# A change to a kernel

A Trainium2 kernel in Tile. Each change is traced through the code before it is run; then its result is given, and at the end why.

## The inputs

From the reference program:

~~~python
D_MODEL = 1024
BATCH = 1
SEQ = 256
DEPTH = 2
PLE_DIM = 256
NSA_HEADS = 8
NSA_HEAD_DIM = 64
NSA_GROUPS = 2
NSA_Q_PER_GROUP = NSA_HEADS // NSA_GROUPS
CMP_BLOCK = 32
CMP_STRIDE = 16
CMP_HIDDEN = 4 * NSA_HEAD_DIM
SLC_BLOCK = 64
N_SELECT = 16
WINDOW = 512
Q_BLOCK = 128
RET_HEADS = 4
RET_HEAD_DIM = 128
RET_CHUNK = 128
ROPE_BASE = 10000.0
D_FF = 4 * D_MODEL
EPS = 1e-6
MASK_VALUE = -1e30
FORCE_SCORE = 1e4
NSA_Q_W = NSA_HEADS * NSA_HEAD_DIM
NSA_KV_W = NSA_GROUPS * NSA_HEAD_DIM
NSA_GATE_W = 3 * NSA_HEADS
RET_W = RET_HEADS * RET_HEAD_DIM
IN_SPLITS = (NSA_Q_W, NSA_KV_W, NSA_KV_W, NSA_KV_W, NSA_KV_W, NSA_KV_W, NSA_KV_W, NSA_GATE_W,
             RET_W, RET_W, RET_W, RET_W, D_MODEL, D_MODEL)
D_IN = sum(IN_SPLITS)
N_META = 16
BLOCK = 128
PAD = BLOCK - N_META
ROPE_THETA = 10000.0
NORM_EPS = 1e-6
MASK_VALUE_2 = -1e30
MLA_HEADS = 8
MLA_Q_LORA = 256
MLA_KV_LORA = 128
MLA_NOPE = 64
MLA_ROPE = 32
MLA_V = 64
MLA_QK = MLA_NOPE + MLA_ROPE
SB_HEADS = 8
def setup_inputs(seed=0):
    out = dict(first_inputs(seed))
    for name, value in second_inputs(seed + 1).items():
        if name != "x":
            out[name + "_2"] = value
    return out
def setup_inputs(seed=0):
    import zlib
    import numpy as np
    out = dict(_drawn_inputs(seed))
    spreads = {}
    factors = {'nsa_q_norm': 4.635,
     'nsa_k_norm': 4.069,
     'cmp_pos_k': 8.0,
     'cmp_pos_v': 3.13,
     'norm_ple': 3.335,
     'ln1_g_2': 6.541,
     'mla_cq_norm_g_2': 8.0,
     'mla_ckv_norm_g_2': 8.0,
     'mla_q_norm_g_2': 8.0,
     'mla_k_norm_g_2': 8.0,
     'diff_q_norm_g_2': 8.0,
     'diff_k_norm_g_2': 8.0,
     'diff_lambda_2': 8.0,
     'diff_out_norm_g_2': 8.0,
     'gate_b_2': 8.0,
     'ln2_g_2': 3.762}
    for name, (base, spread) in spreads.items():
        noise = np.random.default_rng([zlib.crc32(name.encode()), seed]).standard_normal(out[name].shape)
        drawn = base * np.exp(spread * noise) if base else spread * noise
        out[name] = __import__('jax').numpy.asarray(drawn.astype(out[name].dtype))
    for name, factor in factors.items():
        out[name] = (out[name] * factor).astype(out[name].dtype)
    return out
~~~

## The kernel

This version passes the check below. Parts that the changes do not touch are left out, as marked.

~~~python
import math
from contextlib import ExitStack, nullcontext
import numpy as np
import concourse.bass as bass
import concourse.tile as tile
from concourse import mybir
F32 = mybir.dt.float32
F32R = mybir.dt.float32r
AF = mybir.ActivationFunctionType
ALU = mybir.AluOpType
AX = mybir.AxisListType
PSUM = bass.MemoryType.PSUM
P = 128
D = 1024
S = 256
T2 = 272
NM = 16
EPS = 1e-6
NEG = -1e30
def constants():
    f = np.float32
    parts, where, at = [], {}, 0
# ... lines 23 to 49 left out
    sc = 128.0 ** -0.5
# ... lines 51 to 61 left out
    for nm, half, d in (("d", 32, 64), ("m", 16, 32)):
        iv = np.exp(f(-math.log(10000.0)) * (f(2.0) * np.arange(half, dtype=f) / f(d))).astype(f)
        a = (p2[:, None] * iv[None, :]).astype(f)
        for fn, g in (("cos", np.cos), ("sin", np.sin)):
# ... lines 66 to 86 left out
class Null:
    def __getattr__(self, n):
        return self
    def __call__(self, *a, **k):
        return self
    def __getitem__(self, i):
        return self
    def __enter__(self):
        return self
    def __exit__(self, *a):
        return False
# ... lines 98 to 119 left out
    for _ in gen:
# ... lines 121 to 125 left out
RAW, HILO = 3, 4
# ... lines 127 to 129 left out
class Kernel:
    def __init__(self, tc, A, C, out, ctx, plan=None, n1=0, dbg=None):
        self.dry = plan is None
        self.n1 = n1
        self.plan = [] if self.dry else plan
        self.A, self.out, self.dbg = A, out, dbg or {}
        self.tc, self.nc = tc, tc.nc
        self.wi = self.wdone_ = self.nsplit = self.ndma = 0
        self.raws, self.tiles = {}, {}
# ... lines 139 to 145 left out
        self.ps = pool("ps", 2, space=PSUM)
        self.cons = self.cp.tile([P, CONST.shape[1] - N1], F32, name="cons")
        self.ident = self.c("ident")
# ... lines 149 to 151 left out
    def c(self, name, rows=P):
        o, n = CAT[name]
        return self.cons1[:rows, o:o + n] if o < N1 else self.cons[:rows, o - N1:o - N1 + n]
    def acc(self, name="acc"):
        return self.ps.tile([P, 512], F32, name=name, tag="acc", bufs=4)
    def pt(self, name="pt"):
        return self.ps.tile([P, 512], F32, name=name, tag="t", bufs=2)
    def sx(self, name="sx"):
        return self.ps.tile([P, 512], F32, name=name, tag="s", bufs=2)
    def tt(self, out, a, b, op):
        self.nc.vector.tensor_tensor(out, a, b, op)
    def split(self, hi, lo, src, scale=None):
        nc = self.nc
        if scale is None:
            nc.scalar.copy(hi, src)
            return nc.vector.tensor_tensor(lo, src, hi.bitcast(F32), ALU.subtract)
        nc.scalar.mul(hi, src, scale)
        return nc.vector.scalar_tensor_tensor(lo, src, scale, hi.bitcast(F32), ALU.mult, ALU.subtract)
    def small(self, n, name="sm"):
        return self.hp.tile([P, 16], F32, name=name, tag="sm", bufs=24)[:, :n]
    def rsqrt(self, ss, p, n, mul, add, out=None):
        nc = self.nc
        v = self.small(n)[:p]
        r = self.small(n)[:p] if out is None else out
        nc.vector.tensor_scalar(v, ss, mul, add, ALU.mult, ALU.add)
        nc.gpsimd.tensor_tensor(r, v, self.half[:p, :n], ALU.pow)
        return r
    def act_tables(self, k):
        if self.dry:
            return Null()
        return self.nc.scalar.add_instruction(mybir.InstLoadActFuncSet(
            name=self.nc.get_next_instruction_name(), engine=mybir.EngineType.Activation, act_func_set_id=k, ins=[], outs=[]))
    def mm3(self, out, l, r, start, stop):
        mm = self.nc.tensor.matmul
        mm(out, l[0], r[0], start=start, stop=False)
        mm(out, l[0], r[1], start=False, stop=False)
        mm(out, l[1], r[0], start=False, stop=stop)
    def behind(self):
# ... lines 190 to 196 stand in the diff
        else:
            raw = self.wp.tile([P, 1024], F32, name="raw", tag="raw", bufs=RAW)
        self.nc.sync.dma_start(raw[:, :a * n].rearrange("p (a n) -> p a n", n=n), src)
        self.raws[j] = raw
# ... lines 201 to 208 stand in the diff
            lo = self.ap.tile([P, 1024], F32R, name="wlo", tag=f"wlox{e}")
        else:
            hi = self.wp.tile([P, 1024], F32R, name="whi", tag="whi", bufs=HILO)
            lo = self.wp.tile([P, 1024], F32R, name="wlo", tag="wlo", bufs=HILO)
        m = a * n
        self.last = self.split(hi[:, :m], lo[:, :m], raw[:, :m])
        v = lambda t: t[:, :m].rearrange("p (a n) -> p a n", n=n)
        self.tiles[j] = (v(hi), v(lo))
        self.nsplit += 1
    def ahead(self):
        return self.wdone_ + HILO - 1 + (XHILO if self.wdone_ + HILO + XHILO <= self.n1 else 0)
    def pump(self, upto):
        n = len(self.plan)
        while self.nsplit < min(upto, n):
            if self.ndma <= self.nsplit:
                self.wdma()
# ... lines 225 to 236 stand in the diff
    def wdone(self):
        self.wdone_ += 1
        if not self.dry:
            self.pump(self.ahead())
    def tick(self):
        if self.pend and self.pend[0][0] <= 0:
            self.pend.pop(0)[1]()
        self.pend = [(n - 1, f) for n, f in self.pend]
    def flush(self):
        while self.pend:
            self.pend.pop(0)[1]()
    def cols(self, name, i, c0, n, act, evict, lead=False, nk=8, bank=None):
        bank = bank or self.acc
        ps = [bank(), bank()]
        ld = lambda u: self.wload(lambda A: A[name][i][u * 256:(u + 1) * 256, c0:c0 + n].rearrange("(a p) n -> p a n", p=P), 2, n)
# ... lines 252 to 257 left out
        if lead:
            ws = []
            for u in range(nu):
                ws.append(ld(u))
                go(u, ws[u], 0)
# ... lines 263 to 266 left out
            for u in range(nu):
                go(u, ws[u], 1)
                self.wdone()
# ... lines 270 to 282 left out
        ps = {}
# ... lines 284 to 340 left out
    def gains(self, names):
# ... lines 342 to 344 left out
        at = 0
        for nm, w in names:
# ... lines 347 to 350 left out
        pt = self.pt()
        nc.tensor.transpose(pt[:, :n], rows[:n], self.ident[:n, :n])
        nc.vector.tensor_copy(g, pt[:, :n])
        at = 0
        for nm, w in names:
# ... lines 356 to 358 left out
    def put_T(self, src, t, c, dst, scale=None, raw=None):
        pt = self.pt() if t == 0 or raw is None else self.sx()
# ... lines 361 to 371 left out
    def gained(self, x, t, c, g, dst, raw=None):
# ... lines 373 to 387 left out
        for n, src, m in (("rh", "r", 0.5), ("ev", "v", EPS), ("ev64", "v", 64 * EPS), ("vp", "v", 1.0 / P)):
# ... lines 389 to 431 left out
    def heads_rstd(self, src, n, d, mul, add, out=None):
# ... lines 433 to 438 left out
    def block1(self, i, x, h, st, consts, before_gate, finish):
        nc, A, ap, sp = self.nc, self.A, self.ap, self.sp
        T = range(2)
        gq = sp.tile([P, 1], F32, name="gq", tag="gq")
        gk = sp.tile([P, 1], F32, name="gk", tag="gk")
        for t_, nm in ((gq, "nsa_q_norm"), (gk, "nsa_k_norm")):
# ... lines 445 to 447 left out
        for o, nm in ((0, "cmp_pos_k"), (1, "cmp_pos_v")):
# ... lines 449 to 452 left out
        for nm in "kv":
# ... lines 454 to 463 left out
        V = [ap.tile([P, 2, P], F32, name=f"vnsa{t}", tag=f"vnsa{t}") for t in T]
# ... lines 465 to 505 left out
        def ev_rg(t, ps):
            th = sp.tile([P, 512], F32, name="th", tag="A", bufs=2)
            nc.scalar.activation(th, ps, AF.Tanh, scale=st[t]["rh"])
# ... lines 509 to 511 left out
        def ev_m(a, c):
            def ev(t, ps):
# ... lines 514 to 516 left out
                nc.scalar.activation(d[:, c * 512:(c + 1) * 512], ps, AF.Tanh, scale=st[t]["rh"])
# ... lines 518 to 522 left out
        for t in T:
            for a, nm in enumerate(("rcos", "rsin")):
                nc.gpsimd.tensor_scalar(crt[t][:, a], self.c(nm)[:, t * 64:(t + 1) * 64], st[t]["r"], None, ALU.mult)
        fill1 = chain(cg(0, 512, ev_q), cg(1024, 280, ev_w))
        fill2 = chain(cg(1304, 512, rope_ev("q")), cg(1816, 512, rope_ev("k")), cg(2328, 512,
                      lambda t, ps: nc.scalar.mul(rv[t], ps, st[t]["r"])), cg(2840, 512, ev_rg))
        fill3 = chain(*[cg(3352 + D + c * 512, 512, ev_m(1, c)) for c in T])
        fill4 = chain(*[cg(3352 + c * 512, 512, ev_m(0, c)) for c in T])
        kvT = ap.tile([P, 4, S], F32, name="kvT", tag="kvT")
        qT = ap.tile([P, 4, S], F32, name="qT", tag="qT")
        kT = ap.tile([P, 2, 2, S], F32, name="kT", tag="kT")
        cm = {}
        def kv_prep():
            yield 2.0
            for t in T:
                pt = self.pt()
                for a in range(4):
                    nc.tensor.transpose(pt[:, a * P:(a + 1) * P], kvd[t][:, a].rearrange("p b d -> p (b d)"), self.ident)
# ... lines 541 to 548 stand in the diff
                    kv5 = kvT[pr, 2 * o:2 * o + 2].rearrange("p g (n j two) -> p g n j two", n=16, two=2)
                    for jh in range(2):
                        for gg in range(2):
                            nc.vector.tensor_tensor(
# ... lines 553 to 560 stand in the diff
            yield 3.0
            for t in T:
                pt = self.pt()
                for a in range(4):
                    nc.tensor.transpose(pt[:, a * P:(a + 1) * P], kn[t][:, a].rearrange("p b d -> p (b d)"), self.ident)
                nc.scalar.mul(kT[:, :, :, t * P:(t + 1) * P], pt.rearrange("p (b g n) -> p b g n", b=2, g=2), gk)
                pt = self.sx()
                for a in range(4):
                    nc.tensor.transpose(pt[:, a * P:(a + 1) * P], qn[t][:, a * P:(a + 1) * P], self.ident)
# ... lines 570 to 605 stand in the diff
                for a in range(2):
                    nc.tensor.matmul(pc[:32, o * 64:(o + 1) * 64], yT[:, o, a * 32:(a + 1) * 32], w2s[o][:, a], start=a == 0, stop=a == 1)
            vc = sp.tile([32, 64], F32, name="vc", tag="vc", bufs=1)
            nc.scalar.copy(vc, pc[:32, 64:128])
            s = sp.tile([32, 64], F32, name="sqc", tag="sqc", bufs=1)
            ss = self.small(1)[:32]
            nc.scalar.activation(s, pc[:32, :64], AF.Square, accum_out=ss)
            r = self.rsqrt(ss, 32, 1, 1.0 / 64, EPS)
# ... lines 614 to 617 left out
            nc.tensor.transpose(pt[:, :32], kd.rearrange("p a d -> p (a d)"), self.ident[:32, :32])
# ... lines 619 to 621 left out
            for j in range(2):
                pr = slice(j * 64, j * 64 + 64)
                nc.scalar.mul(kcT[pr, :, j * 16:(j + 1) * 16], pt[pr, :32].rearrange("p (g n) -> p g n", g=2), gk[pr])
# ... lines 625 to 627 left out
            cm["kcT"], cm["vb"] = kcT, vb
            yield 2.6
            PcT = sp.tile([P, S], F32, name="PcT", tag="PcT", bufs=1)
            es = []
            for t in T:
                sx = self.sx()[:, :P]
                for hp in range(4):
                    nc.tensor.matmul(sx[:, hp * 32:(hp + 1) * 32], qT[:, hp, t * P:(t + 1) * P], kcT[:, hp // 2], start=True, stop=True)
                e = sp.tile([P, 8, 16], F32, name="ce", tag="ce")
                m = self.small(8)
                bc = lambda a: a.unsqueeze(2).to_broadcast([P, 8, 16])
                bh = lambda nm, n: self.c(nm)[:, t * 16:(t + 1) * 16].unsqueeze(1).to_broadcast([P, n, 16])
                self.tt(e, sx.rearrange("p (h n) -> p h n", h=8), bh("cadd", 8), ALU.add)
                self.tt(e, e, bc(rq[t]), ALU.mult)
                nc.vector.tensor_reduce(m, e, axis=AX.X, op=ALU.max)
# ... lines 643 to 646 left out
                s_ = self.small(8)
# ... lines 648 to 661 left out
        def retention():
# ... lines 663 to 676 left out
            for t in T:
                sx = self.sx()
# ... lines 679 to 690 left out
            ys = []
            for t in T:
                sx = self.sx()
# ... lines 694 to 696 left out
                src = sx.rearrange("p (h e) -> p h e", h=4)
                if t:
                    self.tt(y, px.rearrange("p (h e) -> p h e", h=4), self.c("xi").unsqueeze(2).to_broadcast([P, 4, P]), ALU.mult)
                    self.tt(y, y, src, ALU.add)
                    src = y
# ... lines 702 to 714 left out
        def nsa(ya):
            Ps, PTs, stt = {}, {}, {}
            def s_stage(c, t):
                g = c // 2
                K = P * (t + 1)
                sxs = [self.sx() for _ in range(2)]
                for j in range(2):
                    pr = slice(j * 64, j * 64 + 64)
# ... lines 723 to 730 left out
                s_ = self.small(16)
# ... lines 732 to 741 left out
                for j in range(2):
                    for br in range(2):
                        k = 2 * j + br
                        nc.scalar.activation(pe[j][:, br], pe[j][:, br], AF.Exp, bias=nm[:, k:k + 1], scale=rqc[:, j:j + 1],
                                             accum_out=sm[:, k:k + 1])
                Ps[c, t], stt[c, t] = pe, s_
            def n_stage(c):
                for t in T:
                    s_ = stt.pop((c, t))
# ... lines 751 to 762 left out
            def t_stage(c):
# ... lines 764 to 778 left out
                e1 = sp.tile([P, 4, P], F32, name="e1p", tag="e1p", bufs=2)
                nc.vector.tensor_copy(e1, p1.rearrange("p (b n) -> p b n", b=4))
                PTs[c] = (e0, e1)
            def v_stage(c):
                po = self.acc("po")
                e0, e1 = PTs.pop(c)
                g = c // 2
                gs = slice(g * 64, g * 64 + 64)
# ... lines 787 to 863 left out
        drain(self.ff("", i, h2, slice(0, S), ev2, sp))
# ... lines 865 to 874 left out
        ps = [self.acc("pa")[:wd[m], :n] for m in range(2)]
# ... lines 876 to 906 left out
    def col_sums(self, acc, tiles, mul, add, out=None):
        nc = self.nc
        pt = self.pt()
        n = len(tiles)
        v = self.small(4) if out is None else out
        for j, (q0, nq) in enumerate(tiles):
# ... lines 913 to 925 left out
        pt = self.pt()
        n = tiles[-1][0] + tiles[-1][1]
        f = tiles[0][0]
        for j, (q0, nq) in enumerate(tiles):
# ... lines 930 to 945 left out
        for k, fn in enumerate(("cos", "sin")):
# ... lines 947 to 959 left out
    def block2(self, i, xT, h, head, sqa, rows, last, h_next):
        nc, A, tc, hp, bp = self.nc, self.A, self.tc, self.hp, self.bp
        TL = [(0, 16), (16, 128), (144, 128)]
        QL = TL[1:] if last else TL
        f0 = QL[0][0]
        nq_ = T2 - f0
        QS = slice(f0, T2)
        OS = slice(0, nq_)
        x0 = 16 - f0
        mm = nc.tensor.matmul
# ... lines 970 to 988 left out
        with ExitStack() as cx:
# ... lines 990 to 1047 left out
            fl = {}
# ... lines 1049 to 1075 left out
            def natural_v(vT, name):
                V = [ap.tile([P, 512], F32, name=f"{name}{j}", tag=f"V{j}") for j in range(3)]
# ... lines 1078 to 1103 left out
            mqT = ap.tile([P, 8, T2], F32, name="mqT", tag="mqT")
            mkT = ap.tile([P, 8, T2], F32, name="mkT", tag="mkT")
            Vm = [ap.tile([P, 512], F32, name=f"Vm{j}", tag=f"V{j}") for j in range(3)]
            qsc = ap.tile([P, 2, 3, 8], F32, name="qsc", tag="qsc")
            vq_ = ap.tile([P, 4], F32, name="vq", tag="vq")
            def natural(fn, nkc, n, k0, evict, js):
                w = self.wload(fn, nkc, n)
                for j in js:
                    q0, nq = TL[j]
# ... lines 1113 to 1117 left out
            def mla_prep():
# ... lines 1119 to 1128 left out
                for j, (q0, nq) in enumerate(TL):
                    src = pt[:nq, j * 32:(j + 1) * 32]
# ... lines 1131 to 1149 left out
                def n1(w_):
# ... lines 1151 to 1156 left out
                    nc.vector.tensor_reduce(ss, sq, axis=AX.X, op=ALU.add)
                    if z_ == "k":
                        rs[w_] = self.rsqrt(ss, nq, 8, 1.0 / 96, krs[:nq, j:j + 1])
                    else:
                        self.rsqrt(ss, nq, 8, 1.0, vq[:nq, j:j + 1], qsc[:nq, 0, j])
                def n2(w_):
                    z_, j = work[w_]
                    nq = TL[j][1]
# ... lines 1165 to 1173 left out
                def n3(w_):
                    z_, j = work[w_]
                    q0, nq = TL[j]
                    z, dst, g = (k96[j][:nq], mkT, g96[:96, 1:2]) if z_ == "k" else (q96[j][:nq], mqT, g96[:96, 0:1])
                    for hh in range(2):
                        pt = self.pt()
                        for a in range(4):
                            nc.tensor.transpose(pt[:96, a * P:a * P + nq], z[:, hh * 4 + a], self.ident[:nq, :nq])
                        nc.scalar.mul(dst[:96, hh * 4:hh * 4 + 4, q0:q0 + nq], pt[:96].rearrange("p (a n) -> p a n", a=4)[:, :, :nq], g)
                nw = len(work)
                for s in range(nw + 2):
                    if s < nw:
                        n1(s)
                    if 1 <= s < nw + 1:
                        n2(s - 1)
                    if 2 <= s:
                        n3(s - 2)
                    if s == 0:
                        natural(uq(0, 512), 2, 512, 0, ev_q(0, 512), JQ)
                        natural(uq(512, 256), 2, 256, 0, ev_q(512, 256), JQ)
# ... lines 1194 to 1223 stand in the diff
                nc.vector.reciprocal(s_[:, 10:12], s_[:, 7:9])
            def tr_stage(pe, x):
                pt = self.pt()
                nc.tensor.transpose(pt[:, :P], pe[:, 16:144], self.ident)
                nc.tensor.transpose(pt[:, P:2 * P], pe[:, 176:304], self.ident)
                nc.tensor.transpose(pt[:, 2 * P:3 * P], pe[:, 304:432], self.ident)
                ea = sp.tile([P, 384], F32, name="ea", tag="ea", bufs=4)
                if x:
                    nc.scalar.copy(ea, pt[:, :384])
                else:
                    nc.vector.tensor_copy(ea, pt[:, :384])
                return ea
            def meta_T(PM, nh):
                pt = self.pt()
                aM = sp.tile([P, T2], F32, name="aM", tag="aM", bufs=1)[:nh * 16, :nq_]
                for j, (q0, nq) in enumerate(TL):
                    if isq(j):
                        nc.tensor.transpose(pt[:nh * 16, q0 - f0:q0 - f0 + nq], PM[j][:nq, :nh].rearrange("p h k -> p (h k)"), self.ident[:nq, :nq])
                nc.scalar.copy(aM, pt[:nh * 16, :nq_])
                return aM
            PARTS = [(j, o_, n_) for j, o_, n_ in ((0, 144, 0), (1, 0, 128), (2, 160, 256)) if isq(j)]
            oA = outT("oA")
            def mla_attn():
                PM = new_PM()
                oX = ap.tile([P, 4, S], F32, name="oX", tag="oX")
                vb = meta_v(Vm, 8, 64)
                E, EA = {}, {}
                for s in range(10):
                    if 1 <= s < 9:
                        hd = s - 1
                        pe, s_ = E[hd]
                        rc_stage(s_)
                        for j, o_, n_ in PARTS:
                            nq = TL[j][1]
                            r = s_[:nq, 9 + j:10 + j]
                            nc.gpsimd.tensor_scalar(PM[j][:nq, hd], pe[:nq, o_:o_ + 16], r, None, ALU.mult)
                            if n_:
# ... lines 1261 to 1279 stand in the diff
                    yield 2.8
                aM = meta_T(PM, 8)
                yield 2.8
                for c in range(4):
                    join(oA, vb, aM, oX, c)
            sq_ = ap.tile([P, 4, T2], F32, name="sbq", tag="cqh")
            sk_ = ap.tile([P, 4, T2], F32, name="sbk", tag="cql")
            vT = ap.tile([P, 4, T2], F32, name="vT", tag="cq")
            fill_sb = chain(*[win(416 + b * 256, ev_scaled(sq_, 2 * b, 0.125, ts=QS), ts=QS) for b in range(2)],
                            *[win(928 + b * 256, ev_scaled(sk_, 2 * b)) for b in range(2)],
                            *[win(1440 + b * 256, ev_scaled(vT, 2 * b, raw=True)) for b in range(2)])
            def sb_attn(oB):
                V = natural_v(vT, "Vs")
                vb = meta_v(V, 8, 64)
                oX = ap.tile([P, 4, S], F32, name="oX", tag="oX")
# ... lines 1295 to 1297 left out
                for c in range(4):
                    for hh in range(2):
                        pr = slice(hh * 64, hh * 64 + 64)
                        nc.gpsimd.tensor_copy(KB[pr, c, (2 * c + hh) * 16:(2 * c + hh + 1) * 16], sk_[pr, c, :NM])
                with tc.issue_after(fl["tanh"].ins):
                    ld = self.act_tables(LN_EXP)
                Y = self.acc("Y")[:, :nq_]
                sy = kbs[:, 512:512 + nq_]
                X, SA, SS = {}, {}, {}
                def soft(Z, a):
                    nc.scalar.activation(a, Z, AF.Abs)
# ... lines 1309 to 1340 stand in the diff
                        if f0 == 0:
# ... lines 1342 to 1370 stand in the diff
            dpre = {}
            def fill_diff():
                dpre["qk"] = pre = ap.tile([P, 8, T2], F32, name="dpre", tag="q96")
                dpre["v"] = dv = ap.tile([P, 4, T2], F32, name="dvT", tag="k96")
                for b in range(4):
                    ts = QS if b < 2 else slice(0, T2)
                    yield from win(1952 + b * 256, ev_scaled(pre, 2 * b, raw=True, ts=ts), ts=ts)
                for b in range(2):
                    yield from win(2976 + b * 256, ev_scaled(dv, 2 * b, raw=True))
            def diff_prep():
                pre = dpre["qk"]
                for nm, tg in (("k", "mkT"), ("q", "mqT")):
                    dT[nm] = ap.tile([P, 4, T2], F32, name="dT" + nm, tag=tg)
# ... lines 1384 to 1388 left out
                def n1(w_):
                    nm, j = work[w_]
                    q0, nq = TL[j]
                    o = 0 if nm == "q" else 4
                    pt = self.pt()
                    for a in range(4):
                        nc.tensor.transpose(pt[:nq, a * P:(a + 1) * P], pre[:, o + a, q0:q0 + nq], self.ident)
                    pv = pt[:nq].rearrange("p (n d) -> p n d", n=8)
                    sq = sp.tile([P, 8, 96], F32, name="sqm", tag="sqm", bufs=1)[:nq, :, :64]
                    nc.scalar.activation(sq, pv, AF.Square)
                    ss = self.small(8)[:nq]
                    nc.vector.tensor_reduce(ss, sq, axis=AX.X, op=ALU.add)
                    z = zs[w_] = sp.tile([P, 8, 64], F32, name="dz", tag="pe2", bufs=5)[:nq]
                    self.rope_gained(z.rearrange("p n (a d) -> p n a d", a=2), pv.rearrange("p n (a d) -> p n a d", a=2),
# ... lines 1403 to 1405 left out
                    else:
                        self.rsqrt(ss, nq, 8, 1.0, ve[:nq, 4 + j:5 + j], qsc[:nq, 1, j])
# ... lines 1408 to 1413 left out
                def n3(w_):
                    nm, j = work[w_]
                    q0, nq = TL[j]
                    z = zs.pop(w_)
                    pt = self.pt()
                    for a in range(4):
                        nc.tensor.transpose(pt[:, a * P:a * P + nq], z[:, 2 * a:2 * a + 2].rearrange("p n d -> p (n d)"), self.ident[:nq, :nq])
                    nc.scalar.copy(dT[nm][:, :, q0:q0 + nq], pt.rearrange("p (a n) -> p a n", a=4)[:, :, :nq])
                nw = len(work)
                for s in range(nw + 2):
                    if 2 <= s:
                        n3(s - 2)
                    if s < nw:
                        n1(s)
# ... lines 1428 to 1430 left out
            def diff_attn(before_tail):
                V = natural_v(dpre["v"], "Vd")
                vb = meta_v(V, 4, P)
                PM = new_PM()
                oN_ = ap.tile([P, 3, 4, P], F32, name="oN", tag="k96")
                E, EA = {}, {}
                for s in range(6):
                    if 1 <= s < 5:
                        hd = s - 1
                        (p1, s1), (p2, s2) = E[hd]
                        rc_stage(s1)
                        rc_stage(s2)
                        for j, o_, n_ in PARTS:
                            nq = TL[j][1]
                            r1, r2 = s1[:nq, 9 + j:10 + j], s2[:nq, 9 + j:10 + j]
                            v2 = p2[:nq, o_:o_ + 16 + n_]
                            nc.vector.tensor_scalar(v2, v2, r2, nlam[:nq], ALU.mult, ALU.mult)
                            nc.vector.scalar_tensor_tensor(PM[j][:nq, hd], p1[:nq, o_:o_ + 16], r1, p2[:nq, o_:o_ + 16], ALU.mult, ALU.add)
                            if n_:
# ... lines 1450 to 1459 stand in the diff
                        po = self.acc("po")
                        hs = slice(hd * P, (hd + 1) * P)
                        mm(po[:, :P], ea[:, :P], V[1][:, hs], start=True, stop=True)
                        mm(po[:, P:S], ea[:, P:2 * P], V[1][:, hs], start=True, stop=False)
                        mm(po[:, P:S], ea[:, 2 * P:], V[2][:, hs], start=False, stop=True)
                        nc.scalar.copy(oN_[:, 1:, hd], po[:, :S].rearrange("p (a n) -> p a n", a=2))
                    if 1 <= s < 5:
                        yield 1.0 if i == 0 else 0.85
                        EA[s - 1] = tr_stage(E.pop(s - 1)[0][0], s % 2)
                    yield 1.6 if i == 0 else 1.3
                aM = meta_T(PM, 4)
                yield 2.8
                before_tail()
                oC = fl["oC"] = outT("oC")
                rs = {}
                for j, (q0, nq) in enumerate(TL):
                    if not isq(j):
                        continue
                    pm = self.acc("pm")
                    mm(pm[:nq], aM[:, q0 - f0:q0 - f0 + nq], vb[:64], start=True, stop=True)
                    o = oN_[:nq, j]
                    pv = pm[:nq].rearrange("p (a b) -> p a b", a=4)
                    if j == 0:
                        nc.scalar.copy(o, pv)
                    else:
                        self.tt(o, pv, o, ALU.add)
                    sq = sp.tile([P, 768], F32, name="sqm", tag="sqm", bufs=1)[:nq, :512].rearrange("p (a b) -> p a b", a=4)
                    nc.scalar.activation(sq, o, AF.Square)
                    ss = self.small(4)[:nq]
                    nc.vector.tensor_reduce(ss, sq, axis=AX.X, op=ALU.add)
                    rs[j] = self.rsqrt(ss, nq, 4, 1.0 / P, EPS)
                yield 5.6
                for j, (q0, nq) in enumerate(TL):
# ... lines 1493 to 1515 left out
            def gate_b():
                fl["gB"] = [ap.tile([P, 4, T2], F32, name="gB", tag=f"oT{e}", bufs=2) for e in "hl"]
# ... lines 1518 to 1527 left out
            def gate_c():
                fl["gC"] = [ap.tile([P, 4, T2], F32, name="gC", tag=t) for t in ("cqh", "cql")]
# ... lines 1530 to 1535 left out
            drain(chain(*[branch(2, fl["oC"], gC, p2) for p2 in range(4)]))
# ... lines 1537 to 1598 left out
def program(K, C, stop=None):
    nc, A = K.nc, K.A
# ... lines 1601 to 1604 left out
    with ExitStack() as cx:
        K.ap = cx.enter_context(K.pool("ap", 1))
        K.sp = cx.enter_context(K.pool("sp", 2))
# ... lines 1608 to 1619 left out
        K.cons1 = K.ap.tile([P, N1], F32, name="cons1", tag="cons1")
# ... lines 1621 to 1627 left out
        for i in range(2):
# ... lines 1629 to 1660 left out
            def finish(t, c):
                if i:
                    raw = nx["xT"][:, c * 4:c * 4 + 4, 16 + t * P:16 + (t + 1) * P]
# ... lines 1664 to 1680 left out
        K.n1 = len(K.plan)
    with ExitStack() as cx:
        K.bp = cx.enter_context(K.pool("bp", 1))
# ... lines 1684 to 1689 left out
def body(tc, A, C, out, dbg=None, stop=None):
    with ExitStack() as ctx:
        dry = Kernel(Null(), A, Null(), Null(), ctx)
# ... lines 1693 to 1716 left out
~~~

## The check

Each version is built for the chip and then run in the instruction-level simulator with its race detector on. The run must end, and the outputs must be finite and agree with the reference within bounds. A version can fail by a data race, a semaphore race, a deadlock, NaN or inf, wrong values, a read of memory that it has not written, or a refusal by the build. The simulator fills memory that was never written with NaN and refuses most reads of bytes that still belong to an earlier tile. Tile gives a tile its slot at its first write; tiles of one tag take their slots in the order in which the code first writes them, while other ready work may be reordered; a deadlock over slots is found when the kernel is built.

## Change 1, to the kernel above

~~~diff
--- before.py
+++ after.py
@@ -190,7 +190,7 @@
         return nullcontext() if self.dry else self.tc.issue_after(self.last.ins)
     def wdma(self):
         j = self.ndma
-        src, a, n = self.plan[j]
+        src, a, n, _ = self.plan[j]
         e = j % (RAW + XRAW) - RAW
         if e >= 0 and j < self.n1:
             raw = self.ap.tile([P, 1024], F32, name="raw", tag=f"rawx{e}")
@@ -201,8 +201,12 @@
         self.ndma += 1
     def wsplit(self):
         j = self.nsplit
-        _, a, n = self.plan[j]
+        _, a, n, whole = self.plan[j]
         raw = self.raws.pop(j)
+        if whole:
+            self.tiles[j] = raw[:, :a * n].rearrange("p (a n) -> p a n", n=n)
+            self.nsplit += 1
+            return
         e = j % (HILO + XHILO) - HILO
         if e >= 0 and j < self.n1:
             hi = self.ap.tile([P, 1024], F32R, name="whi", tag=f"whix{e}")
@@ -225,12 +229,12 @@
             self.wsplit()
             while self.ndma < min(self.nsplit + RAW + (XRAW if self.ndma < self.n1 else 0), n):
                 self.wdma()
-    def wload(self, fn, a, n):
+    def wload(self, fn, a, n, whole=False):
         if self.dry:
-            self.plan.append((fn(self.A), a, n))
-            return Null(), Null()
+            self.plan.append((fn(self.A), a, n, whole))
+            return (Null(), Null()) if not whole else Null()
         j = self.wi
-        assert self.plan[j][1:] == (a, n), (j, self.plan[j][1:], a, n)
+        assert self.plan[j][1:] == (a, n, whole), (j, self.plan[j][1:], a, n)
         self.wi += 1
         self.pump(max(j + 1, self.ahead()))
         return self.tiles.pop(j)
@@ -541,8 +545,7 @@
                 nc.scalar.copy(kvT[:, :, t * P:(t + 1) * P], pt.rearrange("p (a n) -> p a n", a=4))
             zz = []
             for o in range(2):
-                zb = sp.tile([P, 16, 2, 16], F32, name="zb", tag="B", bufs=2)
-                z2 = ap.tile([P, 16, 2, 32], F32R, name="z2", tag=f"z2{o}")
+                zb = ap.tile([P, 16, 2, 16], F32, name="zb", tag=f"z2{o}")
                 nc.gpsimd.memset(zb[:, :, :, 15:16], 0.0)
                 for hf in range(2):
                     pr = slice(hf * 64, hf * 64 + 64)
@@ -553,8 +556,7 @@
                                 zb[pr, jh * 8:jh * 8 + 8, gg, 0:15].rearrange("p j n -> p n j"),
                                 kv5[:, gg, jh:jh + 15, :, hf],
                                 posT[pr, o, jh * 8:jh * 8 + 8].unsqueeze(1).to_broadcast([64, 15, 8]), ALU.add)
-                self.split(z2[:, :, 0], z2[:, :, 1], zb.rearrange("p j g n -> p j (g n)"))
-                zz.append(z2.rearrange("p j e n -> p j (e n)"))
+                zz.append(zb.rearrange("p j g n -> p j (g n)"))
                 yield 2.6
             cm["zz"] = zz
         def qk_prep():
@@ -570,36 +572,35 @@
                 nc.scalar.mul(qT[:, :, t * P:(t + 1) * P], pt.rearrange("p (a n) -> p a n", a=4), gq)
                 yield 2.6
         def compress():
-            ys = []
-            for o, nm in ((0, "k"), (1, "v")):
-                z2 = cm["zz"][o]
-                ps = self.acc()[:64, :256]
-                for u in range(4):
-                    w = self.wload(lambda A: A["cmp_w1_" + nm][i][u * 512:(u + 1) * 512].rearrange("(a p) n -> p a n", p=P), 4, 256)
-                    for a in range(4):
-                        j = u * 4 + a
-                        nc.tensor.matmul(ps, z2[:, j], w[0][:, a], start=j == 0, stop=False, skip_group_check=True)
-                        nc.tensor.matmul(ps[:32], z2[:, j, :32], w[1][:, a], start=False, stop=j == 15, skip_group_check=True)
-                    self.wdone()
-                    yield 1.5
-                u = sp.tile([32, 256], F32, name="gu", tag="e1", bufs=3)
-                y = sp.tile([32, 256], F32, name="gy", tag="e1", bufs=3)
-                s = sp.tile([32, 256], F32, name="gs", tag="e1", bufs=3)
-                nc.scalar.copy(s, ps[32:])
-                self.tt(s, s, ps[:32], ALU.add)
-                nc.scalar.activation(u, s, AF.Square)
-                nc.vector.tensor_scalar(u, u, 0.044715, 1.0, ALU.mult, ALU.add)
-                self.tt(u, u, s, ALU.mult)
-                nc.scalar.activation(u, u, AF.Tanh, scale=math.sqrt(2.0 / math.pi))
-                nc.vector.scalar_tensor_tensor(y, u, 1.0, s, ALU.add, ALU.mult)
-                ys.append(y)
+            ps = self.acc()[:, :256]
+            for u in range(4):
+                ws = [self.wload(lambda A: A["cmp_w1_" + nm][i][u * 512:(u + 1) * 512].rearrange("(a p) n -> p a n", p=P), 4, 256, True) for nm in "kv"]
+                for a in range(0, 4, 2):
+                    j = u * 4 + a
+                    for o in range(2):
+                        for e in range(2):
+                            nc.tensor.matmul(ps[o * 64 + e * 32:o * 64 + e * 32 + 32], cm["zz"][o][:, j + e] if not self.dry else Null(),
+                                             ws[o][:, a + e], start=j == 0, stop=j == 14, skip_group_check=True)
+                self.wdone()
+                self.wdone()
+                yield 2.4
+            u, y, s = (sp.tile([P, 256], F32, name="g" + n, tag="e1", bufs=3)[:96] for n in "uys")
+            for o in range(3):
+                nc.scalar.copy(s[o * 32:o * 32 + 32], ps[o * 32 + 32:o * 32 + 64])
+            self.tt(s, s, ps[:96], ALU.add)
+            nc.scalar.activation(u, s, AF.Square)
+            nc.vector.tensor_scalar(u, u, 0.044715, 1.0, ALU.mult, ALU.add)
+            self.tt(u, u, s, ALU.mult)
+            nc.scalar.activation(u, u, AF.Tanh, scale=math.sqrt(2.0 / math.pi))
+            nc.vector.scalar_tensor_tensor(y, u, 1.0, s, ALU.add, ALU.mult)
             yield 5.2
             yT = sp.tile([P, 2, 64], F32, name="gyT", tag="gyT", bufs=1)
-            pt = self.pt()
             for o in range(2):
+                pt = self.sx() if o else self.pt()
                 for a in range(2):
-                    nc.tensor.transpose(pt[:, o * 64 + a * 32:o * 64 + (a + 1) * 32], ys[o][:, a * P:(a + 1) * P], self.ident[:32, :32])
-            nc.scalar.mul(yT.rearrange("p a b -> p (a b)"), pt[:, :P], 0.5)
+                    nc.tensor.transpose(pt[:, a * 32:(a + 1) * 32], y[o * 64:o * 64 + 32, a * P:(a + 1) * P],
+                                        self.ident[o * 64:o * 64 + 32, o * 64:o * 64 + 32])
+                nc.scalar.mul(yT[:, o], pt[:, :64], 0.5)
             yield 2.6
             pc = self.pt()
             for o in range(2):
@@ -1194,30 +1195,41 @@
                     yield 3.6
             def new_PM():
                 return [sp.tile([P, 8, 16], F32, name=f"PM{j}", tag=f"PM{j}", bufs=1) for j in range(3)]
-            def sc_stage(q, k, z, m):
-                ps = self.sx()
-                pe = sp.tile([P, 512], F32, name="pe", tag="pe2", bufs=5)
-                s_ = self.small(12)
+            def sc_stage(maps, z):
                 at = {0: 144, 1: 0, 2: 160}
                 js = [j for j in range(3) if isq(j)]
+                pss = [self.sx() for _ in maps]
                 for j in js[-2:] + js[:-2]:
                     q0, nq = TL[j]
-                    mm(ps[:nq, at[j]:at[j] + q0 + nq], q[:, q0:q0 + nq], k[:, :q0 + nq], start=True, stop=True)
-                for j in js:
-                    q0, nq = TL[j]
-                    K = q0 + nq
-                    nc.vector.tensor_tensor_reduce(
-                        out=pe[:nq, at[j]:at[j] + K], in0=ps[:nq, at[j]:at[j] + K], in1=self.c("maskz")[:nq, 144 - q0:144 - q0 + K],
-                        scale=1.0, scalar=-3.0e38, op0=ALU.add, op1=ALU.max, accum_out=s_[:nq, j:j + 1])
-                sc = qsc[:, z, :, m]
-                if f0 == 0:
-                    nc.vector.scalar_tensor_tensor(s_[:NM, 3:4], s_[:NM, 0:1], -1.0, sc[:NM, 0:1], ALU.mult, ALU.mult)
-                nc.vector.scalar_tensor_tensor(s_[:, 4:6], s_[:, 1:3], -1.0, sc[:, 1:3], ALU.mult, ALU.mult)
-                for j in js:
-                    q0, nq = TL[j]
-                    v = pe[:nq, at[j]:at[j] + q0 + nq]
-                    nc.scalar.activation(v, v, AF.Exp, bias=s_[:nq, 3 + j:4 + j], scale=sc[:nq, j:j + 1], accum_out=s_[:nq, 6 + j:7 + j])
-                return pe, s_
+                    for ps, (q, k, m) in zip(pss, maps):
+                        mm(ps[:nq, at[j]:at[j] + q0 + nq], q[:, q0:q0 + nq], k[:, :q0 + nq], start=True, stop=True)
+                out = []
+                for ps, (q, k, m) in zip(pss, maps):
+                    pe = sp.tile([P, 512], F32, name="pe", tag="pe2", bufs=5)
+                    s_ = self.small(12)
+                    for j in js:
+                        q0, nq = TL[j]
+                        K = q0 + nq
+                        nc.vector.tensor_tensor_reduce(
+                            out=pe[:nq, at[j]:at[j] + K], in0=ps[:nq, at[j]:at[j] + K], in1=self.c("maskz")[:nq, 144 - q0:144 - q0 + K],
+                            scale=1.0, scalar=-3.0e38, op0=ALU.add, op1=ALU.max, accum_out=s_[:nq, j:j + 1])
+                    sc = qsc[:, z, :, m]
+                    if f0 == 0:
+                        nc.vector.scalar_tensor_tensor(s_[:NM, 3:4], s_[:NM, 0:1], -1.0, sc[:NM, 0:1], ALU.mult, ALU.mult)
+                    nc.vector.scalar_tensor_tensor(s_[:, 4:6], s_[:, 1:3], -1.0, sc[:, 1:3], ALU.mult, ALU.mult)
+                    for j in js:
+                        q0, nq = TL[j]
+                        v = pe[:nq, at[j]:at[j] + q0 + nq]
+                        nc.scalar.activation(v, v, AF.Exp, bias=s_[:nq, 3 + j:4 + j], scale=sc[:nq, j:j + 1], accum_out=s_[:nq, 6 + j:7 + j])
+                    out.append((pe, s_))
+                return out
+            def pv_pair(V, c, ea, oX):
+                po = self.acc("po")
+                for k0, k1, n0 in ((0, 256, 0), (256, 384, P)):
+                    for x in range(2):
+                        vs = slice((2 * c + x) * 64, (2 * c + x + 1) * 64)
+                        mm(po[x * 64:x * 64 + 64, n0:S], V[1 if n0 == 0 else 2][:, vs], ea[x][:, k0:k1], start=n0 == 0, stop=n0 > 0, skip_group_check=True)
+                nc.scalar.copy(oX[:, c], po[:, :S])
             def rc_stage(s_):
                 if f0 == 0:
                     nc.vector.reciprocal(s_[:NM, 9:10], s_[:NM, 6:7])
@@ -1261,19 +1273,11 @@
                                 v = pe[:nq, o_ + 16:o_ + 16 + n_]
                                 nc.vector.tensor_scalar(v, v, r, None, ALU.mult)
                     if s < 8:
-                        E[s] = sc_stage(mqT[:96, s], mkT[:96, s], 0, s)
+                        E[s] = sc_stage([(mqT[:96, s], mkT[:96, s], s)], 0)[0]
                     if 2 <= s:
                         hd = s - 2
-                        c, hh = hd // 2, hd % 2
-                        if hh == 0:
-                            po = self.acc("po")
-                        ea = EA.pop(hd)
-                        pr = slice(hh * 64, hh * 64 + 64)
-                        vs = slice(hd * 64, hd * 64 + 64)
-                        mm(po[pr, :S], Vm[1][:, vs], ea[:, :256], start=True, stop=False, skip_group_check=True)
-                        mm(po[pr, P:S], Vm[2][:, vs], ea[:, 256:], start=False, stop=True, skip_group_check=True)
-                        if hh:
-                            nc.scalar.copy(oX[:, c], po[:, :S])
+                        if hd % 2:
+                            pv_pair(Vm, hd // 2, [EA.pop(hd - 1), EA.pop(hd)], oX)
                     if 1 <= s < 9:
                         yield 1.4
                         EA[s - 1] = tr_stage(E.pop(s - 1)[0], s % 2)
@@ -1309,32 +1313,20 @@
                     with tc.issue_after(ld.ins):
                         nc.scalar.activation(a, a, AF.Exp, scale=-1.0)
                         nc.scalar.activation(a, a, AF.Ln, bias=1.0)
-                def pv(hd):
-                    c, hh = hd // 2, hd % 2
-                    pr = slice(hh * 64, hh * 64 + 64)
-                    vs = slice(hd * 64, hd * 64 + 64)
-                    if hh == 0:
-                        X["po"] = self.acc("po")
-                    po = X["po"]
-                    ex = SA.pop(hd)
-                    mm(po[pr, :S], V[1][:, vs], ex[:, :256], start=True, stop=False, skip_group_check=True)
-                    mm(po[pr, P:S], V[2][:, vs], ex[:, 256:], start=False, stop=True, skip_group_check=True)
-                    if hh:
-                        nc.scalar.copy(oX[:, c], po[:, :S])
                 yield 1.4
-                for s in range(10):
-                    if s < 8:
-                        c, hh = s // 2, s % 2
-                        pr = slice(hh * 64, hh * 64 + 64)
-                        x_ = X[s] = self.sx("X")[:, :384]
-                        mm(x_[:, :256], sk_[pr, c, 16:144], sq_[pr, c, 16:272], start=True, stop=False, skip_group_check=True)
-                        mm(x_[:, 256:], sk_[pr, c, 144:272], sq_[pr, c, 144:272], start=False, stop=False, skip_group_check=True)
-                        for b in (0, 256):
-                            self.tt(x_[:, b:b + P], x_[:, b:b + P], self.c("smask"), ALU.add)
-                        a = sp.tile([P, 512], F32, name="sa", tag="pe2", bufs=5)[:, :384]
-                        soft(x_, a)
-                        nc.vector.scalar_tensor_tensor(a, x_, 0.0, a, ALU.max, ALU.add)
-                        SA[s] = a
+                for s in range(5):
+                    if s < 4:
+                        xs = X[s] = [self.sx("X")[:, :384] for _ in range(2)]
+                        for k0, n0, n1 in ((16, 0, 256), (144, 256, 384)):
+                            for x in range(2):
+                                pr = slice(x * 64, x * 64 + 64)
+                                mm(xs[x][:, n0:n1], sk_[pr, s, k0:k0 + P], sq_[pr, s, k0:272], start=n0 == 0, stop=False, skip_group_check=True)
+                        SA[s] = [sp.tile([P, 512], F32, name="sa", tag="pe2", bufs=5)[:, :384] for _ in range(2)]
+                        for x_, a in zip(xs, SA[s]):
+                            for b in (0, 256):
+                                self.tt(x_[:, b:b + P], x_[:, b:b + P], self.c("smask"), ALU.add)
+                            soft(x_, a)
+                            nc.vector.scalar_tensor_tensor(a, x_, 0.0, a, ALU.max, ALU.add)
                     if s == 0:
                         for c in range(4):
                             mm(Y, KB[:, c], sq_[:, c, QS], start=c == 0, stop=False, skip_group_check=True)
@@ -1342,29 +1334,28 @@
                             self.tt(Y[:, :NM], Y[:, :NM], self.c("smeta"), ALU.add)
                         soft(Y, sy)
                         nc.vector.scalar_tensor_tensor(sy, Y, 0.0, sy, ALU.max, ALU.add)
-                    yield 4.2 if s == 0 else 1.4
-                    if 1 <= s < 9:
-                        hd = s - 1
-                        x_, a = X.pop(hd), SA[hd]
-                        mm(x_, self.c("ntri"), a, start=False, stop=False, skip_group_check=True)
-                        mm(x_[:, 128:256], self.c("nall"), a[:, 256:], start=False, stop=True, skip_group_check=True)
-                        if hd == 0:
+                    if 1 <= s:
+                        for x, (a, _) in enumerate(SS[s - 1]):
+                            hd = 2 * s - 2 + x
+                            nh = self.c("nallh")[:, 112 - 16 * hd:240 - 16 * hd]
+                            mm(Y[:, x0:], nh, a[:, :256], start=False, stop=hd == 7, skip_group_check=True)
+                        if s == 4:
+                            aM = sp.tile([P, T2], F32, name="aM", tag="aM", bufs=1)[:, :nq_]
+                            fl["exp"] = nc.scalar.activation(aM, Y, AF.Exp)
+                        pv_pair(V, s - 1, [ex for _, ex in SS.pop(s - 1)], oX)
+                    yield 6.4 if s < 4 else 2.8
+                    if s < 4:
+                        SS[s] = []
+                        for x_, a in zip(X.pop(s), SA.pop(s)):
+                            mm(x_, self.c("ntri"), a, start=False, stop=False, skip_group_check=True)
+                            mm(x_[:, 128:256], self.c("nall"), a[:, 256:], start=False, stop=True, skip_group_check=True)
+                            ex = sp.tile([P, 384], F32, name="ex", tag="ea", bufs=4)
+                            nc.scalar.activation(ex, x_, AF.Exp)
+                            self.tt(a[:, 128:256], a[:, 128:256], a[:, 256:], ALU.add)
+                            SS[s].append((a, ex))
+                        if s == 0:
                             mm(Y, self.c("bdtri"), sy, start=False, stop=False, skip_group_check=True)
-                        self.tt(a[:, 128:256], a[:, 128:256], a[:, 256:], ALU.add)
-                        SS[hd] = a
-                        ex = sp.tile([P, 384], F32, name="ex", tag="ea", bufs=4)
-                        nc.scalar.activation(ex, x_, AF.Exp)
-                        SA[hd] = ex
-                    if 2 <= s:
-                        hd = s - 2
-                        nh = self.c("nallh")[:, 112 - 16 * hd:240 - 16 * hd]
-                        mm(Y[:, x0:], nh, SS.pop(hd)[:, :256], start=False, stop=hd == 7, skip_group_check=True)
-                    if s == 9:
-                        aM = sp.tile([P, T2], F32, name="aM", tag="aM", bufs=1)[:, :nq_]
-                        fl["exp"] = nc.scalar.activation(aM, Y, AF.Exp)
-                    if 2 <= s:
-                        pv(s - 2)
-                    yield 2.8
+                        yield 2.6
                 for c in range(4):
                     join(oB, vb, aM, oX, c)
             dT = {}
@@ -1450,10 +1441,8 @@
                                 v1 = p1[:nq, o_ + 16:o_ + 16 + n_]
                                 nc.vector.scalar_tensor_tensor(v1, v1, r1, p2[:nq, o_ + 16:o_ + 16 + n_], ALU.mult, ALU.add)
                     if s < 4:
-                        E[s] = []
-                        for x in range(2):
-                            E[s].append(sc_stage(dT["q"][x * 64:x * 64 + 64, s], dT["k"][x * 64:x * 64 + 64, s], 1, 2 * s + x))
-                            yield 0.7 if i == 0 else 0.55
+                        E[s] = sc_stage([(dT["q"][x * 64:x * 64 + 64, s], dT["k"][x * 64:x * 64 + 64, s], 2 * s + x) for x in range(2)], 1)
+                        yield 1.4 if i == 0 else 1.1
                     if 2 <= s:
                         hd = s - 2
                         ea = EA.pop(hd)
~~~

### Trace

1. Hunks in order.
- `wdma`, `wsplit`, `wload`: a `whole` flag. A whole tile skips the split and hands out the `raw` tile itself (tags `raw` with bufs RAW=3, and `rawx{e}`).
- `kv_prep`: `zb` moves to `ap`, tag `z2{o}`, F32 [P,16,2,16]; `z2` and its split are removed.
- `compress`: k and v share one `acc` bank in four quadrants; two whole weights per trip; quadrant-shifting copies; `yT` filled from `pt` and `sx`.
- `sc_stage`: takes a list of maps, one `sx` tile each; tag `pe2` (5).
- `pv_pair`: new, uses `po` (`acc`) and tag `ea` (4).
- `mla_attn`: `ea` tiles are consumed in pairs.
- `sb_attn`: 5 trips of two heads; tags `s` (2), `pe2`, `ea`; bank `Y`.
- `diff_attn`: one `sc_stage` call with two maps.

2. Raw slot numbering. A DMA j takes slot class `e = j % (RAW + XRAW) - RAW`. With R = RAW+XRAW, each cycle of R DMAs gives three `raw` tiles and one of each `rawx`, so DMA j+R reuses the slot of j if the `raw` slots are taken in turn. For `rawx` this assumes `ap` has one buffer, and `K.pool("ap", 1)` says so. `compress` runs in block1, so `j < self.n1`. Slot reuse needs every reader of the old tile to be finished.

3. Can `pump` issue the reusing DMA before the readers? After `wsplit` of j, nsplit = j+1, and DMAs run while `ndma < nsplit + RAW + XRAW`, so up to index j+R. In the old code the only reader of raw j was the split, traced just before. Now the readers of a whole raw j are the matmuls in `compress`, traced much later. `pump` splits up to `ahead()` = `wdone_ + HILO - 1` = wdone_+3, plus XHILO.

4. Run of `compress`. Taking no fill load between the trips, let the whole tiles be plan indices J..J+7 and w = wdone_.
- At u=0, w≈J. The two `wload`s leave nsplit ≥ J+3, with DMAs traced up to J+2+R or beyond.
- DMA J+R wants J's slot. It is freed after the u=0 matmuls, which need only DMAs J and J+1 and `zz`.
- DMA J+R therefore waits until those matmuls finish. They do not depend on that DMA, so no cycle exists yet.
- In general the matmuls on tile j need DMA j, and DMA j needs the readers of j−R. For whole j−R those are PE matmuls earlier in program order. For ordinary j−R it is a split.

5. Can a split that waits on a blocked DMA sit ahead of work the blocked matmuls need?
- At w = J+6 (u=3), `ahead()` ≥ J+9, so tile J+8, an ordinary tile, is split on ACT and DVE.
- It needs DMA J+8, which needs slot J+8−R. With R ≥ 3 that index is ≤ J+5, read by the u ≤ 2 matmuls.
- With XHILO added, splits reach J+8+XHILO and need slot J+8+XHILO−R. That can be J+6 or J+7, whose matmuls are traced later.
- Those matmuls need only PE, DMA and `zz`. `zz` is written by DVE and Pool in `kv_prep`, before `compress` reads `cm["zz"]`.
- Tile schedules an instruction when its slot is free and may reorder other ready work, so a waiting split does not block unrelated evacuations.
- A hard cycle can come from a same-tag first-write order. `whi` tiles are first written in plan order, and whole tiles take none, which loosens that ring.
- XRAW, XHILO and the interleaving of `compress` with the fill chains are left out. The printed lines show no cycle.

6. `compress` accumulation.
- The loop gives j = 0,2,…,14, and `j + e` covers 0..15. `ws[o][:, a + e]` matches weight chunk u*4+a+e.
- The output quadrant is o*64+e*32: 0, 32, 64, 96, with M=32.
- `start=j == 0` fires once in each quadrant. The Trainium skill, "PSUM — Partial Sum Buffer", states that groups in different quadrants of one bank are independent and that different column tiles may share a bank.
- The late-binding lambda over `nm` is called at once by `fn(self.A)` in the dry pass.
- Both operands are now F32: `zb` and `raw`.
- `zb` columns 0:15 come from the DVE adds and column 15 from the memset, so all 32 columns are written.

7. The evacuation.
- `s[0:32]` ← `ps[32:64]`, `s[32:64]` ← `ps[64:96]`, `s[64:96]` ← `ps[96:128]`.
- Adding `ps[:96]` gives rows 0:32 = k even + odd, rows 64:96 = v even + odd, and rows 32:64 = a finite mixture.
- The mixture passes through Square and Tanh, stays finite, and is never transposed.
- `tt(s, s, ps[:96])` has one PSUM input and both operands start at partition 0.
- Tag `e1` has bufs 3 and three live tiles: `s` is written first, then `u`, then `y`. Three slots fit exactly. The tile grows in partitions only, so bytes per partition are unchanged.

8. `yT`. The o=1 transposes read `y[64:96]` with `ident[64:96, 64:96]`, which is an identity block in row tile 64. They go to `sx` while o=0 goes to `pt`, so the two row tiles write different banks. `yT[:, o]` is [P,64] with halves a*32, which matches the later `yT[:, o, a * 32:(a + 1) * 32]`.

9. `pv_pair`.
- First pass: `ea[:, 0:256]` into `po[x*64:+64, 0:256]` with start, for x=0 and x=1 in disjoint quadrants.
- Second pass: `ea[:, 256:384]` into columns 128:256, accumulating.
- Head 2c+x uses V columns (2c+x)*64, as before.
- In `mla_attn` at s=3, EA0 and EA1 are popped and EA2 is made afterwards. At s=4 EA3 is made, and at s=5 the pair is popped. At s=9, hd=7, EA6 and EA7 exist because EA7 was made at s=8. At most 2 tiles are live, against 4 slots.

10. `sc_stage` with two maps. Two `sx` tiles fill both slots of tag `s`, and the row tiles 0 and 64 write separate banks. In `diff_attn` at step s, `pe2` holds E[s−1] (2 tiles) plus E[s] (2 tiles), which is 4 of 5. The regions 0:144, 160:432 and 144:160 are disjoint, and each matmul starts and stops alone.

11. `sb_attn`.
- Score slices: k0=16 gives q 16:272 (256 columns, into 0:256). k0=144 gives q 144:272 (128 columns, into 256:384). Both match the old code.
- The second matmul has `start=False` and overwrites, because the first cleared the bank's bits. Both leave their bits set, so `ntri` then accumulates onto the DVE-masked data.
- X[s] takes both `s` slots. They are released by the Exp at the end of trip s, which precedes X[s+1] in program order.
- Of `sb_attn`'s own tiles, `pe2` holds SA[s] (2) plus SS[s−1] (2) = 4. `ea` holds 2 at a time.
- The fold `a[:,128:256] += a[:,256:]` comes after the `ntri` and `nall` reads and before the `nh` read.
- Order on `Y`: KB matmuls and `soft(Y)` at s=0, then `bdtri` at the end of s=0, then `nh` for hd = 0,1 at s=1 up to hd = 6,7 at s=4, then `aM`.
- At s=4 one yield remains and `pv_pair(V, 3, …)` runs. All four `oX` columns are written before `join`.
- Whether a filler interleaved at the yields takes an `sx` tile while both X tiles are held is in left-out lines. Such a tile would wait only for the Exp, which does not depend on it.

12. Weighing. Indices, accumulation flags and bank separation all close on printed lines. The riskiest new access is the whole `raw` tile, held until the `compress` matmuls while `wdma` already targets its slot. On the printed lines the readers of j need no later DMA, so a slot deadlock on `raw` is likely only through unseen interleaving. Next in rank is a builder refusal of the output tile at partition 96 in `compress`. The Trainium skill, "TensorE: Matmul & The Clock Gate", allows tile positions 0/32/64/96. The forecast is a pass.

Verdict before the run: it passes the check (chance of passing: 62 in 100).

### Result

The version passed the check. It also gave the right result on a Trainium2 chip.

## Why change 1 passed

A near version failed with a data race:

~~~text
PsumBankConflict: PSUM bank conflict (core 0): PE WRITE(pt_836) and the earlier PE WRITE(pt_836) both use PSUM bank 0, partitions 0-31, and nothing orders them: the earlier instruction is PE instruction #328 and engine PE is only synchronized with PE instructions through #290. PSUM collision: two Tensor Engine matmuls from different row tiles (stationary operands at SBUF partitions 0 and 64, tiling mode 32x128) write the same PSUM bank quadrant (partitions 0-127 and 0-127) without ordering. The PE array runs different row tiles of one tiling mode concurrently; on trn2 this is NRT error 1004 (PSUM_COLLISION) at 4 or more fp32 columns per matmul and silently wrong sums at 1-2 columns.
[cut]
~~~

From that version to this one:

~~~diff
--- before.py
+++ after.py
@@ -596,10 +596,10 @@
             yield 5.2
             yT = sp.tile([P, 2, 64], F32, name="gyT", tag="gyT", bufs=1)
-            pt = self.pt()
             for o in range(2):
+                pt = self.sx() if o else self.pt()
                 for a in range(2):
-                    nc.tensor.transpose(pt[:, o * 64 + a * 32:o * 64 + (a + 1) * 32], y[o * 64:o * 64 + 32, a * P:(a + 1) * P],
+                    nc.tensor.transpose(pt[:, a * 32:(a + 1) * 32], y[o * 64:o * 64 + 32, a * P:(a + 1) * P],
                                         self.ident[o * 64:o * 64 + 32, o * 64:o * 64 + 32])
-            nc.scalar.mul(yT.rearrange("p a b -> p (a b)"), pt[:, :P], 0.5)
+                nc.scalar.mul(yT[:, o], pt[:, :64], 0.5)
             yield 2.6
             pc = self.pt()
~~~

The most fragile place was the pair of transposes that build `yT` in `compress`. The change moves the v half of `y` to partition 64, so the o=0 transposes read `y[0:32]` and the o=1 transposes read `y[64:96]`: two PE row tiles. In the earlier kernel both `ys[o]` started at partition 0 with `self.ident[:32, :32]`, one row tile, so one `pt` was safe.

The rule comes from the Trainium skill, "PSUM — Partial Sum Buffer", and the message states the same: different row tiles of one tiling mode must not write the same PSUM bank quadrant without ordering. The near version shows that disjoint columns do not help.

The near version kept a single `pt = self.pt()` and wrote columns 0:64 for o=0 and 64:128 for o=1. Its message names two PE writes of `pt_836` in bank 0, stationary operands at partitions 0 and 64, tiling mode 32x128; these are one transpose of each o, since that shared `pt` is all that the two versions differ in. Each writes 32 fp32 columns, above the 4 at which the message gives error 1004 on trn2.

The line that keeps it right is `pt = self.sx() if o else self.pt()`: tags `t` and `s` are separate [P, 512] fp32 tiles, a bank each, evacuated by `nc.scalar.mul(yT[:, o], pt[:, :64], 0.5)`. `sc_stage` and `sb_attn` likewise give row tiles 0 and 64 one `sx` tile each.

The trace in hindsight. Step 8 decided it: the o=0 and o=1 row tiles write different banks; steps 6, 9, 10 and 11 closed the other PSUM sharing. Step 4's "need only DMAs J and J+1 and `zz`", repeated in step 5, is false: the `compress` matmuls also need an `acc` slot, one of 4, released by an earlier reader. Steps 4, 5 and 11 rested on left-out lines (XRAW, XHILO, the interleaving at the yields). The result settles both doubts of step 12: the build found no slot deadlock on `raw`, and it accepted the output at partition 96, which also gave right values on the chip.

To carry over. When a change packs two operands at different start partitions (here 0 and 64) and feeds each to TensorE, check every later transpose or matmul on them: different row tiles of one tiling mode must not write the same PSUM bank quadrant without ordering, and disjoint columns of one bank still collide; here separate PSUM tiles keep them apart.
